# A change to a kernel

A Trainium2 kernel in Tile. Each change is traced through the code before it is run; then its result is given, and at the end why.

## The inputs

From the reference program:

~~~python
D_MODEL = 1024
BATCH = 1
SEQ = 512
DEPTH = 1
GRID_W = 64
N_MEM = 256
HEAD_DIM = 64
MIX_WIDTH = D_MODEL
POOL_WIDTH = MIX_WIDTH // 4
POOL_WINDOWS = (2, 4, 8, 16)
POOL_GROUP = POOL_WIDTH // len(POOL_WINDOWS)
MLSTM_WIDTH = MIX_WIDTH // 4
MLSTM_HEADS = MLSTM_WIDTH // HEAD_DIM
MLSTM_CHUNK = 128
MLSTM_CONV = 5
ATTN_Q_WIDTH = MIX_WIDTH // 2
ATTN_Q_HEADS = ATTN_Q_WIDTH // HEAD_DIM
ATTN_KV_HEADS = ATTN_Q_HEADS // 4
ATTN_KV_WIDTH = ATTN_KV_HEADS * HEAD_DIM
Q_BLOCK = 128
ROPE_THETA = 10000.0
IN_SPLITS = (POOL_WIDTH, MLSTM_WIDTH, MLSTM_WIDTH, MLSTM_WIDTH, MLSTM_WIDTH,
             2 * MLSTM_HEADS, 2 * MLSTM_HEADS, ATTN_Q_WIDTH, ATTN_KV_WIDTH, ATTN_KV_WIDTH)
IN_COLS = sum(IN_SPLITS)
CA_HEADS = 4
CA_WIDTH = D_MODEL // 2
CA_HEAD_DIM = CA_WIDTH // CA_HEADS
N_EXPERTS = 16
EC_CAPACITY_FACTOR = 2
D_FF_EXPERT = 2 * D_MODEL
EPS = 1e-6
F32 = jnp.float32
CTX_LEN = 256
MLA_HEADS = 8
MLA_NOPE = 64
MLA_ROPE = 32
MLA_V = 64
Q_LORA = 256
KV_LORA = 128
def setup_inputs(seed=0):
    out = dict(first_inputs(seed))
    for name, value in second_inputs(seed + 1).items():
        if name != "x":
            out[name + "_2"] = value
    return out
def setup_inputs(seed=0):
    import zlib
    import numpy as np
    out = dict(_drawn_inputs(seed))
    spreads = {}
    factors = {'mlstm_norm_g': 3.433,
     'q_norm_g': 8.0,
     'k_norm_g': 8.0,
     'norm_mem_g': 5.406,
     'ctx_2': 5.752,
     'b_mod_2': 8.0,
     'norm_g_2': 8.0,
     'g_cq_2': 8.0,
     'w_uq_2': 5.453,
     'g_ckv_2': 8.0,
     'rpb_2': 55.545}
    for name, (base, spread) in spreads.items():
        noise = np.random.default_rng([zlib.crc32(name.encode()), seed]).standard_normal(out[name].shape)
        drawn = base * np.exp(spread * noise) if base else spread * noise
        out[name] = jnp.asarray(drawn.astype(out[name].dtype))
    for name, factor in factors.items():
        out[name] = (out[name] * factor).astype(out[name].dtype)
    return out
~~~

## The kernel

This version passes the check below. Parts that the changes do not touch are left out, as marked.

~~~python
import math
from contextlib import ExitStack
import concourse.bass as bass
import concourse.tile as tile
from concourse import mybir
from concourse._compat import with_exitstack
F32 = mybir.dt.float32
F32R = mybir.dt.float32r
BF = mybir.dt.bfloat16
I32 = mybir.dt.int32
AF = mybir.ActivationFunctionType
OP = mybir.AluOpType
# ... lines 13 to 32 left out
PXE=1
NW_=9
# ... lines 35 to 49 left out
P3W=2
P3H=6
P3L=2
EPS = 1e-6
ORDER = ("s0 O0 o0 O1 n0 o1 s1 o2 s2 t0 O2 n1 O3 t1 o3 n3 n2 t3 f3 q0 t2 c1 c0 q1 f1 f2 v0 c3 c2 W1 W0 v1 f0 "
         "w0 w1 a0 W2 a1 b0 w2 d0 b1 W3 d1 a2 w3 b2 a3 d2 b3 d3")
C_ID, C_TRG, C_TRI, C_ONE, C_SEL = 0, 128, 256, 384, 385
NSEL = 44
C_BM = C_SEL + NSEL
# ... lines 59 to 66 stand in the diff
@with_exitstack
def body(ctx, tc, a, stop=None, dump=None):
    nc = tc.nc
    V, S, G, T = nc.vector, nc.scalar, nc.gpsimd, nc.tensor
    dump = dump or (lambda name, ap: None)
    uid = [0]
    def nm(p):
        uid[0] += 1
        return f"{p}{uid[0]}"
    class Pool:
        def __init__(self, name, side, sizes):
            self.cm = ExitStack()
            self.p = self.cm.enter_context(tc.tile_pool(name=name, bufs=1, side=side, reuse_waits="tile"))
            ctx.enter_context(self.cm)
            self.sizes = sizes
        def __call__(self, tag, shape, dt=F32, name=None):
            return self.p.tile(list(shape), dt, name=nm(name or tag), tag=tag, bufs=self.sizes[tag])
        def close(self):
            self.cm.close()
    con = ctx.enter_context(tc.tile_pool(name="con", bufs=1, side="left"))
    sm = ctx.enter_context(tc.tile_pool(name="sm", bufs=3, side="left"))
    ptn = ctx.enter_context(tc.tile_pool(name="ptn", bufs=1, space=bass.MemoryType.PSUM, reuse_waits="tile"))
    PS = {}
    def psum(**tags):
# ... lines 91 to 94 left out
        PS["pool"] = cm.enter_context(
            tc.tile_pool(name=nm("psum"), bufs=1, space=bass.MemoryType.PSUM, reuse_waits="tile"))
        ctx.enter_context(cm)
        PS.update(tags)
    def ps(shape=(128, 512), dt=F32, tag="ps"):
        if tag == "tn":
            return ptn.tile(list(shape), dt, name=nm("ps"), tag=tag, bufs=2)
        return PS["pool"].tile(list(shape), dt, name=nm("ps"), tag=tag, bufs=PS[tag])
    def mm(out, l, r, st, sp):
        T.matmul(out, l, r, start=st, stop=sp)
    def mm3(out, L, R, st, sp):
        T.matmul(out, L[0], R[0], start=st, stop=False)
        T.matmul(out, L[0], R[1], start=False, stop=False)
        T.matmul(out, L[1], R[0], start=False, stop=sp)
    def evac_hl(hi, lo, p):
        S.activation(hi, p, AF.Copy)
        V.tensor_sub(lo, p, hi.bitcast(F32))
    def tsl(t):
        return slice(t * 128, (t + 1) * 128)
    def rsqrt(ss, n, w, name, keep=None):
        v = rs_tile(w, name, "v")
        V.tensor_scalar(v, ss, 1.0 / n, EPS, op0=OP.mult, op1=OP.add)
        return rsqrt_of(v, w, name, keep)
    def rs_tile(w, name, n):
        return sm.tile([128, w], F32, name=nm(name + n), tag=f"rs{n}{w}", bufs={6: 1, 8: 1, 16: 2}.get(w, 3))
# ... lines 120 to 126 left out
        for _ in range(3):
# ... lines 128 to 134 left out
    class HL:
# ... lines 136 to 139 left out
        def buf(self, i):
            if self.h[i] is None:
                self.h[i] = self.pool(self.tag, [128, self.per, self.n], F32R, self.name + "h")
                tag = self.last if self.last and i == len(self.l) - 1 else self.tag
                self.l[i] = self.pool(tag, [128, self.per, self.n], F32R, self.name + "l")
            return self.h[i], self.l[i]
# ... lines 146 to 149 left out
        def blk(self, i, j0, j1, s):
            h, l = self.buf(i)
            return h[:, j0:j1, s], l[:, j0:j1, s]
    class WStream:
        def __init__(self, pool, specs, pools, loads=3, raw="w4", part="h4"):
# ... lines 155 to 160 left out
        def load(self, upto):
            while self.nl < min(upto, len(self.specs)):
                src, k0, nk, c0, n, _ = self.specs[self.nl]
                cs = c0 if isinstance(c0, tuple) else ((c0, n),)
                w = self.pool(self.raw_t, [128, nk, sum(m for _, m in cs)], F32, "w")
                o = 0
                for c, m in cs:
                    nc.sync.dma_start(
                        w[:, :, o:o + m],
                        src[k0 * 128:(k0 + nk) * 128, c:c + m].rearrange("(k p) c -> p k c", p=128))
                    o += m
                self.raw[self.nl] = w
                self.nl += 1
# ... lines 174 to 190 left out
        def get(self, i):
            self.split(i + 1)
            return self.parts[i]
# ... lines 194 to 196 left out
        def ahead(self, upto):
            self.split(upto)
            self.load(upto + self.loads)
    def transpose_hl(src, dst, t, tag="tn"):
# ... lines 201 to 207 left out
    def sumsq(src, junk):
        ss = sm.tile([128, 1], F32, name=nm("ss"), tag="ss1")
        S.activation(junk, src, AF.Square, accum_out=ss)
        return ss
    def rms_tok(pool, src, grow, tag="b4"):
        o = pool(tag, [128, 1024], F32, "xn")
        r = rsqrt(sumsq(src, o), 1024, 1, "rn")
        V.scalar_tensor_tensor(o, src, r, grow, op0=OP.mult, op1=OP.mult)
# ... lines 216 to 226 left out
    class Filler:
# ... lines 228 to 230 left out
        def add(self, g):
# ... lines 232 to 241 left out
    def rows(dst, c0, n, eng=None):
        (eng or nc.gpsimd).dma_start(dst, a["rows"][0:1, c0:c0 + n].to_broadcast([128, n]))
# ... lines 244 to 248 left out
    cst = con.tile([128, NCST], F32, name="cst")
    cols = con.tile([128, NCOL], F32, name="cols")
    w_in = a["w_in"][0]
    nc.scalar.dma_start(cst[:, :C_ID + 128], a["cst"][:, :C_ID + 128])
    ident = cst[:, C_ID:C_ID + 128]
# ... lines 254 to 257 left out
    mrow = con.tile([128, R_NMEM - R_QG], F32, name="mrow")
    V.memset(csil[:, 0:1], 0.0)
    S.activation(csil[:, 0:1], csil[:, 0:1], AF.Tanh)
    psum(pp=4, mo=1, pl=1)
    mid = Pool("mid", "right", {"b8": 3, "r8": 1, "m8": 1})
# ... lines 263 to 271 left out
    specs = [(src, k0, 4, c, n, None) for src, c, n in blocks for k0 in (0, 4)]
# ... lines 273 to 301 left out
    def tok_block(w, n, act, nt=4, nk=8, ak0=0, tag="pp"):
        per = 2 if n <= 256 else 1
        for t in range(nt):
            if t % per == 0:
                p = ps(tag=tag)
            pv = p[:, (t % per) * n:(t % per) * n + n]
# ... lines 308 to 322 left out
                p = ps(tag="pp")
# ... lines 324 to 345 left out
    for n, (o, sc) in (("k", (R_KG - R_QG, 1.0)), ("q", (0, 0.125))):
# ... lines 347 to 353 left out
    def head_norm_rope(src, nh, tab, dst):
# ... lines 355 to 358 left out
        ss = sm.tile([128, 4 * nh], F32, name=nm("hss"), tag=f"hss{nh}", bufs=nh // 2)
# ... lines 360 to 406 left out
    gts = con.tile([128, 4, 16], F32, name="gts")
# ... lines 408 to 421 left out
            p = ps(tag="pp")
# ... lines 423 to 434 left out
        for t, _, p in tok_block(w, 264, hn):
# ... lines 436 to 451 left out
        V.tensor_tensor(t1, t1, f, op=OP.min)
        S.activation(t1, t1, AF.Exp)
        S.activation(t1, t1, AF.Ln, bias=1.0)
        V.scalar_tensor_tensor(lf, f, 0.0, t1, op0=OP.min, op1=OP.subtract)
# ... lines 456 to 499 left out
        S.activation(thr, thr, AF.Exp, scale=-1.0)
# ... lines 501 to 511 left out
            p = ps(tag="pp")
# ... lines 513 to 536 left out
    def side_sig():
        for m in range(4):
            sg = pi("b2", [128, 512], F32, "sg")
# ... lines 540 to 544 left out
        S.activation(og, og, AF.Tanh, scale=0.5)
        cc = cols[:, G_C:G_C + 16]
        S.activation(csil, cc, AF.Tanh, scale=0.5)
        V.scalar_tensor_tensor(csil, csil, 1.0, cc, op0=OP.add, op1=OP.mult)
# ... lines 549 to 559 left out
        for _ in g:
            pass
    pi.close()
    psum(sc=2, po=1, ms=2, pp=1)
# ... lines 564 to 568 left out
        p = ps((128, 256), tag="pp")
        for hf in range(2):
# ... lines 571 to 584 left out
    def attn():
# ... lines 586 to 598 left out
        def scores(u):
            t, pr = units[u]
            pp = [ps(tag="sc"), ps(tag="sc")]
# ... lines 602 to 619 left out
        def turn(u):
            out = []
            for hf in range(2):
                pp = ps((128, 4, 128), tag="tn")
# ... lines 624 to 632 left out
        def pv(u):
# ... lines 634 to 636 left out
            kv = pr // 2
# ... lines 638 to 657 left out
    def mlstm():
        hs = pB("hs", [128, 4, 4, 64], F32, "hs")
        A = {}
        def scores(h):
            hr = slice((h % 2) * 64, (h % 2) * 64 + 64)
            Ds = [pB("d2", [128, 640], F32, "D") for _ in range(4)]
            for d in range(2):
# ... lines 665 to 667 left out
                for s in range(4):
# ... lines 669 to 671 left out
                    else:
                        S.activation(Ds[s][:, nf:], z[:, :640 - nf], AF.Exp, scale=-1.0,
                                     bias=atok[:, s, 32 + h:33 + h])
            for s in range(4):
# ... lines 676 to 680 left out
                G.affine_select(D[:, 0:128], D[:, 0:128], pattern=[[1, 128]], compare_op=OP.is_ge, fill=0.0,
                                base=0, channel_multiplier=-1)
# ... lines 683 to 688 left out
        def values(h):
            hh = hs[:, :, h]
            t2 = pB("mt", [128, 4, 64], F32, "t2")
            for d in range(2):
                p = ps(tag="ms")
                order = range(4) if d == 0 else range(3, -1, -1)
# ... lines 695 to 703 left out
                p2 = ps(tag="ms")[:, :260].rearrange("p (t c) -> p t c", t=4)
# ... lines 705 to 714 left out
            ss = sm.tile([128, 4], F32, name=nm("mss"), tag="mss")
# ... lines 716 to 736 left out
    ga, gm, gd = attn(), mlstm(), modul()
# ... lines 738 to 743 left out
        for _ in g:
            pass
    if stop == "attn":
        for k in range(8):
            dump(f"yh{k}", yT(k)[0].bitcast(F32))
            dump(f"yl{k}", yT(k)[1].bitcast(F32))
        dump("mk", mk.rearrange("p a b -> p (a b)"))
        dump("mv", mv.rearrange("p a b -> p (a b)"))
        dump("thr", thr.rearrange("p a b -> p (a b)"))
        return
    pB.close()
    pa.close()
    psum(**P1P)
    NW, NW1, NT = NW_, 4, 12
    ring = [f"w{r}" for r in range(NW)]
    pools_e = {"x": Pool("pe1x", "right", {r: 1 for r in ring[1:NW1]})}
    def slot(r, shape, name):
        return pools_e["z" if r >= NW1 else "x"](ring[r], shape, F32, name)
# ... lines 762 to 773 stand in the diff
                w = mid(("r8", "m8")[j], [128, 2, 1024], F32, "we")
                nc.sync.dma_start(w, src[:, 2 * j:2 * j + 2])
# ... lines 776 to 788 stand in the diff
        def __call__(self, tag, shape, dt, name):
            if self.n % 4 == 0:
# ... lines 791 to 797 stand in the diff
    grow = pb("e4", [128, 1024], F32, "grow")
    rows(grow, R_NMEM, 1024)
    def out_rows(t, act, w0, cs):
        for c in cs:
            p = ps()
            for i in range(2):
                h, l = ws.get(w0 + 2 * c + i)
                for k in range(4):
                    mm3(p[:, 256 * i:256 * i + 256], act(k), (h[:, k], l[:, k]), k == 0, k == 3)
            xs = x[:, t, 512 * c:512 * c + 512]
            V.tensor_add(xs, xs, p)
    h2T = [HL(mid, "b8", 8, 8, 256, "h2T", r) for r in ("r8", None)]
# ... lines 810 to 812 left out
    def mem_turn(t):
        transpose_hl(nx.pop(t), h2T[t // 2], t % 2, TN[t])
# ... lines 815 to 827 left out
        m = sm.tile([128, 4], F32, name=nm("mm"), tag="mm4")
# ... lines 829 to 874 left out
        for j0 in (0, 4):
# ... lines 876 to 887 left out
        p = ps(tag="pp")
# ... lines 889 to 900 left out
        V.tensor_scalar(av, av, e, None, op0=OP.mult)
# ... lines 902 to 904 left out
    steps = dict(
        s=lambda i: ws.ahead(splits[i]), o=lambda t: out_rows(t, lambda k: yT(k, tsl(t)), W_O0, (0,)),
        O=lambda t: out_rows(t, lambda k: yT(k, tsl(t)), W_O0, (1,)), n=mem_norm,
        t=mem_turn, q=mem_q, c=mem_scores, v=mem_out, w=lambda t: mem_wo(t, (0,)), W=lambda t: mem_wo(t, (1,)), f=lambda i: wx.first(i, i + 1), a=router_turn, b=router_aff, d=router_norm)
    for v in ORDER.split():
        steps[v[0]](int(v[1]))
    if stop == "aff":
        dump("mrow", mrow)
        dump("x2", x.rearrange("p a b -> p (a b)"))
        for i in range(2):
            dump(f"xn3{i}", xn3[i].rearrange("p a b -> p (a b)"))
        dump("aff", aff.rearrange("p a b -> p (a b)"))
        return
    pb.close()
    pw.close()
    psum(gu=3, dn=1, sc=2)
    p2 = Pool("p2", "left", {"b2": PB2, "xe": PXE})
    pools_e["z"] = Pool("pe2", "right", {r: 1 for r in ring[NW1:]})
    for r in range(NW1, NW):
# ... lines 924 to 929 stand in the diff
    work = [p2("b2", [48, 256], F32, "work") for _ in range(2)]
    V.tensor_copy(work[0], p[:48, :256])
    best = p2("b2", [48, 64], F32, "best")
    bidx = p2("b2", [48, 64], mybir.dt.uint32, "bidx")
    for r in range(8):
        c = slice(8 * r, 8 * r + 8)
        src, dst = work[r % 2], work[1 - r % 2]
        V.max(best[:, c], src)
        V.max_index(bidx[:, c], best[:, c], src)
        if r < 7:
            V.match_replace(dst, best[:, c], src, -1.0)
    both = p2("b2", [48, 2, 2, 64], F32, "both")
    G.memset(both, 0.0)
    for h in range(2):
        r = slice(32 * h, 32 * h + 16)
        twice = lambda v: v[r, None, ::1 - 2 * h].to_broadcast([16, 2, 64])
        V.tensor_copy(both[r, 0], twice(best))
        V.tensor_scalar(both[r, 1], twice(bidx), 256.0 * h, None, op0=OP.add)
    p = ps((128, 2, 64), tag="tn")
    for i in range(2):
        T.transpose(p[:, i, :48], both[:, i].rearrange("p a b -> p (a b)"), ident[:48, :48])
    gate = con.tile([128, 16], F32, name="gate")
    tokc = con.tile([128, 2, 8], F32, name="tokc")
    g2, t2 = (p2("b2", [128, 2, 16], F32, "halves") for _ in range(2))
    ge = sm.tile([128, 16], F32, name="ge", bufs=1)
    S.activation(t2, p[:, 1].rearrange("p (h e) -> p h e", e=32)[:, :, :16], AF.Copy)
    V.tensor_copy(g2, p[:, 0].rearrange("p (h e) -> p h e", e=32)[:, :, :16])
    V.tensor_tensor(ge, g2[:, 0], g2[:, 1], op=OP.is_ge)
    V.tensor_sub(t2[:, 0], t2[:, 0], t2[:, 1])
    V.tensor_mul(t2[:, 0], t2[:, 0], ge)
    td = [t2[:, h].rearrange("p (q e) -> p e q", e=2) for h in range(2)]
    V.tensor_add(tokc[0:64], td[0][0:64], td[1][0:64])
# ... lines 962 to 975 stand in the diff
        ot = p2("b2", [128, 4, 128], F32, "otT")
        S.activation(ot, p, AF.Copy)
        xe = XE[q] = p2("xe", [128, 8, 128], F32, "xe")
        for g in range(8 // n):
            p = ps((128, n, 128), tag="tn")
            for j in range(n):
                k = n * g + j
                for t in range(4):
                    mm(p[:, j], xn3[t // 2][:, t % 2, k * 128:(k + 1) * 128], ot[:, t], t == 0, t == 3)
            gc = cols[:, G_FFN + n * g:G_FFN + n * g + n]
            if n == 1 and g % 2:
                S.activation(xe[:, g], p[:, 0], AF.Copy, scale=gc)
            else:
                V.tensor_mul(xe[:, n * g:n * g + n], p, gc[:, :, None].to_broadcast([128, n, 128]))
# ... lines 990 to 996 stand in the diff
                mm(p, ot[d][:, tsl(t)], y[:, 2 * d], True, False)
                mm(p, ot[d][:, tsl(t)], y[:, 2 * d + 1], False, True)
                xs = x[:, t, 512 * d:512 * d + 512]
                V.tensor_add(xs, xs, p)
            yield
    def run(g, n=99):
        for _ in range(n):
            if next(g, 0) == 0:
# ... lines 1005 to 1021 stand in the diff
        def act(pg, pu):
            h = p2("b2", [128, 512], F32, "hid")
            S.activation(h, pg, AF.Silu)
            V.tensor_mul(h, h, pu)
            return h
        def turn(h):
            p = ps((128, 4, 128), tag="tn")
            for j in range(4):
                T.transpose(p[:, j], h[:, tsl(j)], ident)
            hT = p2("b2", [128, 4, 128], F32, "hT")
            S.activation(hT, p, AF.Copy)
            return hT
# ... lines 1034 to 1047 stand in the diff
        mid_a(1)
        pg = up(2)
        h0 = turn(h0)
        h1 = act(pg, up(3))
        mid_b(0)
        p = ps(tag="dn")
        down(0, h0, p)
        h1 = turn(h1)
        mid_b(1)
        down(1, h1, p)
        if i == 0:
            Y[q] = mid("b8", [128, 4, 512], F32R, "y")
        for d in range(2):
            r = slice(64 * (d ^ i), 64 * (d ^ i) + 64)
            g = gate[r, e:e + 1]
            S.activation(Y[q][r, 2 * d], p[r], AF.Copy, scale=g)
            V.scalar_tensor_tensor(Y[q][r, 2 * d + 1], p[r], g, Y[q][r, 2 * d].bitcast(F32),
# ... lines 1065 to 1122 stand in the diff
    sc = iter(())
    ga = iter(())
    for e in range(NEX):
        q, i = divmod(e, 2)
        if i == 0:
            if q:
                sc = scatter(q - 1)
            expert(e, lambda n: run(sc, 1 + 3 * n), lambda n: None, lambda: run(first, 1))
        elif q < 7:
# ... lines 1132 to 1139 stand in the diff
    run(scatter(7))
    if stop == "x3":
        dump("x3", x.rearrange("p a b -> p (a b)"))
        return
# ... lines 1144 to 1150 stand in the diff
    specs += blk(160, 1)
    specs += [(a["w_uq_2"][0], 0, 2, 384 * i, 384, None) for i in range(2)]
    specs += [(w_ukv, 0, 1, 512, 512, None), (w_ukv, 0, 1, 0, 512, "u2")]
    X_KB, X_UQ, X_UV, X_UK = 4, 6, 8, 9
    X_G, X_O, X = {}, {}, {}
    def gate_specs(i, n):
        X_G[i, n] = len(specs)
        return blk((2976, 4000)[n] + 256 * i, 1)
    def add_specs(order):
        nonlocal specs
        for v in order.split():
            if v[0] == "G":
# ... lines 1163 to 1166 left out
            else:
                X[v] = len(specs)
                specs += blk(*{"K": (416, 1), "Q": (1952, 2), "V": (672, 2), "A": (1440, 2), "B": (2464, 2)}[v])
# ... lines 1170 to 1175 left out
        specs += [(a["w_ob_2"][0], 0, 4, 256 * i, 256, None)]
    X_OUT = len(specs)
    specs += [(a["w_out_2"][0], k, 4, 256 * i, 256, "b8" if i == 3 else None) for i in range(4) for k in (0, 4)]
    pools3 = {}
    w3 = WStream(p3, specs, pools3, loads=P3L)
    def gated(i, w):
        if i >= X_OUT:
            c = specs[i][3]
# ... lines 1184 to 1203 stand in the diff
        ss = sm.tile([128, 2, 2], F32, name=nm("fss"), tag="fss", bufs=2)
        for i in range(2):
            xt = x[:, 2 * q + i]
            S.activation(h[:, i], xt, AF.Square, accum_out=ss[:, 0, i:i + 1])
            V.tensor_mul(xt, xt, cx["g"][:, 1])
            S.activation(h[:, i], xt, AF.Square, accum_out=ss[:, 1, i:i + 1])
        v = rs_tile(4, "fn", "v")
        V.tensor_scalar(v[:, 0:2], ss[:, 0], 1.0 / 1024, EPS, op0=OP.mult, op1=OP.add)
        V.tensor_scalar(ss[:, 0], v[:, 0:2], EPS, None, op0=OP.mult)
        V.scalar_tensor_tensor(v[:, 2:4], ss[:, 1], 1.0 / 1024, ss[:, 0], op0=OP.mult, op1=OP.add)
# ... lines 1214 to 1222 stand in the diff
        h = hn2[t // 2][:, t % 2]
        for i in range(2):
# ... lines 1225 to 1250 stand in the diff
    pools_e["x"].close()
    mid.close()
    p3m = Pool("p3m", "left", {"b8": 3, "b2": 4, "b3": 4})
    pm = pools3["u2"] = Pool("pm", "right", {"kr": 3, "kt": MKT, "P": MP, "PT": MPT, "b12": 1, "u2": 2, "qt": MQT, "q1": MQ1})
    rope2 = pm("q1", [128, 2, 4, 32], F32, "rope2")
    nc.gpsimd.dma_start(rope2, a["rope2"])
    tck = p3m("b8", [128, 6, 160], F32, "tck")
    tcq = p3m("b8", [128, 4, 256], F32, "tcq")
# ... lines 1259 to 1280 stand in the diff
        S.activation(junk, pp[t][:, 160:416], AF.Square, accum_out=ssq[:, t:t + 1])
        V.tensor_copy(tck[:, t], pp[t][:, :160])
        S.activation(tcq[:, t], pp[t][:, 160:416], AF.Copy)
    rq = rsqrt(ssq, 256, 4, "rcq")
    V.tensor_mul(tcq, tcq, rq[:, :, None].to_broadcast([128, 4, 256]))
    rk = rsqrt(ssk, 128, 6, "rck")
    V.tensor_mul(tck[:, :, :128], tck[:, :, :128], rk[:, :, None].to_broadcast([128, 6, 128]))
    def hl_gain(h, l, p, g):
        S.activation(h, p, AF.Copy, scale=g)
        V.scalar_tensor_tensor(l, p, g, h.bitcast(F32), op0=OP.mult, op1=OP.subtract)
    def rope_2d(v):
        nh = v.shape[2]
        tmp = pm("q1", [128, 4, nh, 32], F32, "rt")
        for s in range(2):
            for e in range(2):
                i, j = 16 * s + 8 * e, 16 * s + 8 * (1 - e)
                G.tensor_mul(tmp[:, :, :, i:i + 8], v[:, :, :, j:j + 8],
# ... lines 1298 to 1315 left out
            p = ps(tag="pp")
# ... lines 1317 to 1340 left out
        p = ps(tag="pp")
# ... lines 1342 to 1348 left out
    def tok_fill(x0, dst, scale=1.0):
# ... lines 1350 to 1378 left out
    def latent():
# ... lines 1380 to 1401 left out
            p = ps((128, 1024), tag="sc")[:, :768]
# ... lines 1403 to 1422 left out
        def pv(n):
            pr, t, _ = subs[n]
# ... lines 1425 to 1485 left out
    parts = [[p3m("b8", [128, 4, 512], F32R, n) for n in ("oh", "ol")]]
# ... lines 1487 to 1495 left out
        p = ps((128, 4, 128), tag="sc")
# ... lines 1497 to 1508 left out
    def near():
# ... lines 1510 to 1512 left out
        def bias(b, pr):
# ... lines 1514 to 1523 left out
        def queries(u):
            b, pr = units[u]
            q2 = pn("b1", [128, 2, 2, 64], F32, "q2")
            src = qb[b][:, 128 * pr:128 * pr + 128].rearrange("p (h d) -> p h d", h=2)
# ... lines 1528 to 1542 left out
                p = ps(tag="sc")
# ... lines 1544 to 1565 left out
        def pv(u):
# ... lines 1567 to 1624 left out
    psum(pp=6)
    pf = Pool("pf", "right", {"b8": PFB, "b2": PF2})
    gout = p3("b4", [128, 1024], F32, "gout")
    for c in range(2):
        p = ps((128, 2, 256), tag="pp")
        for hf in range(2):
            r = C_SEL + 32 * hf + 2 * (4 + c)
            mm(p[:, hf], cst[:, r:r + 1].to_broadcast([128, 128]), mrow, True, True)
        S.activation(gout[:, 512 * c:512 * c + 512], p.rearrange("p a b -> p (a b)"), AF.Copy, scale=0.5)
    parts.append([pf("b8", [128, 4, 512], F32R, n) for n in ("oh", "ol")])
    for m in range(4):
        G.tensor_mul(obT[:, m], obT[:, m], zbT[m])
        evac_hl(parts[1][0][:, m], parts[1][1][:, m], obT[:, m])
    ymT = HL(pf, "b8", 4, 8, 512, "ymT")
    for i in range(4):
        if i == GI:
            gates((3, 1), lambda: p3m("b3", [128, 512], F32, "sg"), "pp")
        out_proj(i, 1, "pp")
# ... lines 1643 to 1651 stand in the diff
        for k in range(8):
            dump(f"yh{k}", ymT(k)[0].bitcast(F32))
        for n, v in zip(("oh", "ol"), parts[1]):
            dump(n, v.rearrange("p a b -> p (a b)").bitcast(F32))
        return
    pools3["b8"] = pf
    gfin = p3("b4", [128, 1024], F32, "gfin")
    rows(gfin, R_FIN2, 1024)
    ss = sm.tile([128, 3, 4], F32, name="oss", bufs=1)
    def add_out(t, n, p, c, q=None):
        V.tensor_add(x[:, t:t + n, c], x[:, t:t + n, c], p)
        if q is not None:
            o = pf("b2", [128, 512], F32, "o")[:, :c.stop - c.start]
            S.activation(o, x[:, t, c], AF.Square, accum_out=ss[:, q, t:t + 1])
    for i in range(2):
        w = w3.pair(X_OUT + 2 * i)
        for t0, nt, p in tok_block(w, 256, ymT):
            add_out(t0, 2, p, slice(256 * i, 256 * i + 256))
            w3.ahead(X_OUT + 2 * i + 2 + t0 // 2)
    c = slice(0, 512)
    for t in range(4):
        o = pf("b2", [128, 512], F32, "o")
        S.activation(o, x[:, t, c], AF.Square, accum_out=ss[:, 0, t:t + 1])
        G.tensor_mul(x[:, t, c], x[:, t, c], gfin[:, c])
    w = [w3.pair(X_OUT + 4 + 2 * i) for i in range(2)]
    for t in range(4):
        for i in range(2):
            p = ps(tag="pp")[:, :256]
            for k in range(8):
                mm3(p, ymT(k, tsl(t)), w[i](k), k == 0, k == 7)
            add_out(t, 1, p[:, None], slice(512 + 256 * i, 768 + 256 * i), 1 + i)
        V.tensor_add(ss[:, 0, t:t + 1], ss[:, 0, t:t + 1], ss[:, 1, t:t + 1])
        V.tensor_add(ss[:, 0, t:t + 1], ss[:, 0, t:t + 1], ss[:, 2, t:t + 1])
# ... lines 1685 to 1692 stand in the diff
    i = np.arange(128)
    cst[:, C_ID:C_ID + 128] = np.eye(128)
    cst[:, C_TRG:C_TRG + 128] = i[:, None] >= i[None, :]
    cst[:, C_TRI:C_TRI + 128] = i[:, None] <= i[None, :]
    cst[:, C_ONE] = 1
    cst[:, C_SEL:C_BM] = (i[:, None] % 64) == np.arange(NSEL)[None]
    cst[:, C_SUM:] = (i[:, None] % 32) == np.arange(16)[None]
    cst[:6, C_BM:C_SUM] = np.arange(6)[:, None] == np.arange(32)[None] // 2
    t = np.arange(512)
    f = np.float32(10000.0) ** (-np.arange(16, dtype=np.float32) / np.float32(16))
    ang = np.concatenate([(t // 64).astype(np.float32)[:, None] * f,
                          (t % 64).astype(np.float32)[:, None] * f], 1).astype(np.float32)
    cs = np.repeat(np.cos(ang), 2, axis=1)
    sn = np.repeat(np.sin(ang), 2, axis=1)
    sn[:, 0::2] *= -1
    rope1 = np.stack([cs, sn]).reshape(2, 4, 128, 64).transpose(2, 0, 1, 3)
# ... lines 1709 to 1716 left out
    for g, win in enumerate((2, 4, 8, 16)):
        n = np.minimum(t + win // 2, 512) - np.maximum(t - win // 2, 0)
        inv[(g % 2) * 64:(g % 2) * 64 + 64, g // 2] = 1.0 / n
    q, k = np.arange(128), np.arange(256)
    qc, kc = 8 * (q // 64) + q % 8, 8 * (k // 64 - 1) + k % 8
    mask = np.zeros((128, 3, 256), np.float32)
    for m, c0 in enumerate((0, 16, 48)):
        d = c0 + kc[None] - np.clip(c0 + qc - 8, 0, 48)[:, None]
        mask[:, m] = np.where((d >= 0) & (d < 16) & (c0 + kc >= 0) & (c0 + kc < 64), 0.0, -1e30)
    return {"mask": mask, "invw": inv, "cst": cst, "rope2": np.ascontiguousarray(rope2, dtype=np.float32), "rope1": np.ascontiguousarray(rope1, dtype=np.float32)}
def layout(inp):
    import numpy as np
    A = {k: np.asarray(v) for k, v in inp.items()}
    def col(v):
        return v.reshape(-1, 128).T
    conv = A["mlstm_conv_w"][0].reshape(5, 4, 128).transpose(2, 1, 0).reshape(128, 20)
# ... lines 1733 to 1739 stand in the diff
        A["norm_mix_g"][0], A["mlstm_gate_b"][0], A["mlstm_norm_g"][0], qg, sw(qg), kg, sw(kg),
        A["norm_mem_g"][0], A["norm_ffn_g"][0], A["final_norm_g"], A["norm_g_2"][0],
        bm, A["final_g_2"]])[None]
# ... lines 1743 to 1754 stand in the diff
    dr = (k % 64) // 8 - (q % 64) // 8 + 7
    dc = np.clip(8 * (k // 64 - 1) + k % 8 - 8 * (q // 64) - q % 8 + 15, 0, 30)
    out["bias"] = np.ascontiguousarray(A["rpb_2"][0][:, dr, dc].transpose(1, 0, 2))
    out["cols"] = np.ascontiguousarray(cols)
    out["rows"] = np.ascontiguousarray(rows)
    out.update(consts())
    return out
def kernel(**inputs):
# ... lines 1763 to 1776 left out
~~~

## The check

Each version is built for the chip and then run in the instruction-level simulator with its race detector on. The run must end, and the outputs must be finite and agree with the reference within bounds. A version can fail by a data race, a semaphore race, a deadlock, NaN or inf, wrong values, a read of memory that it has not written, or a refusal by the build. The simulator fills memory that was never written with NaN and refuses most reads of bytes that still belong to an earlier tile. Tile gives a tile its slot at its first write; tiles of one tag take their slots in the order in which the code first writes them, while other ready work may be reordered; a deadlock over slots is found when the kernel is built. The race detector takes semaphore waits and drains, with what follows from them, as order. Queue order serves between TensorE's matmuls and transposes, except in the row-tile case below; on another engine it does not order a compute instruction's write after an earlier compute instruction's read, whatever the distance. It also counts as data races, when nothing orders them, two engines on one PSUM bank and 32-partition quadrant, reads included; two matmuls from different row tiles of one tiling mode into one bank and quadrant; and two Pool instructions in which different Q7 cores both read or both write the same 16 partitions, the cores being counted from each operand's start partition. A wait on an engine's compute instruction covers its earlier compute instructions. Most reads of SBUF or PSUM bytes last written under another tensor's name are refused, padding included.

## Change 1, to the kernel above

~~~diff
--- before.py
+++ after.py
@@ -59,8 +59,8 @@
 C_SUM = C_BM + 32
 NCST = C_SUM + 16
 G_POOL, G_CONV, G_GCQ, G_GCKV = 0, 2, 22, 24
-G_C, G_FFN = 25, 41
-NCOL = 49
+G_C, G_FFN, G_2 = 25, 41, 49
+NCOL = 57
 R_MIX, R_GB, R_MN, R_QG, R_QGS, R_KG, R_KGS = 0, 1024, 1040, 1296, 1360, 1424, 1488
 R_NMEM, R_NFFN, R_FIN, R_G2, R_BM, R_FIN2 = 1552, 2576, 3600, 4624, 5648, 8720
 NROW = 9744
@@ -762,12 +762,16 @@
     class Raw:
         def __init__(self, specs):
             self.specs, self.tiles, self.nl = specs, {}, NW
+            self.slot = {i: (i + 2) % NW for i in range(NW)}
         def fetch(self, i):
-            r, src = (i - len(self.specs)) % NW, self.specs[i]
+            r, src = self.slot[i], self.specs[i]
             if r:
                 w = slot(r, [128, 4, 1024], "we")
-                nc.sync.dma_start(w, src)
-                self.tiles[i] = [w[:, k] for k in range(4)]
+                if len(src.shape) == 2:
+                    nc.sync.dma_start(w.rearrange("p a b -> p (a b)")[:, :src.shape[1]], src)
+                else:
+                    nc.sync.dma_start(w, src)
+                self.tiles[i] = w
                 return
             self.tiles[i] = []
             for j in range(2):
@@ -776,13 +780,17 @@
                 self.tiles[i] += [w[:, 0], w[:, 1]]
         def first(self, r0, r1):
             for r in range(r0, r1):
-                self.fetch((r + len(self.specs)) % NW)
-        def load(self, upto):
-            while self.nl < min(upto, len(self.specs)):
+                self.fetch((r - 2) % NW)
+        def use(self, i):
+            return self.tiles.pop(i)
+        def rows(self, i):
+            w = self.use(i)
+            return w if isinstance(w, list) else [w[:, k] for k in range(4)]
+        def done(self, i):
+            if self.nl < len(self.specs):
+                self.slot[self.nl] = self.slot[i]
                 self.fetch(self.nl)
                 self.nl += 1
-        def use(self, i):
-            return self.tiles.pop(i)
     class QParts:
         def __init__(self):
             self.n, self.t = 0, None
@@ -791,7 +799,11 @@
                 self.t = pools_e["x"](ring[1 + self.n // 4], [128, 4] + shape[1:], dt, name)
             self.n += 1
             return self.t[:, (self.n - 1) % 4]
-    wx = Raw([a["expert_w"][e, i] for e in range(16) for i in range(NT)])
+    CE, NC = 10, 4
+    flat = lambda v: v.rearrange("p a b -> p (a b)")
+    wx = Raw([a["expert_w"][e, i] for e in range(CE) for i in range(NT)]
+             + [flat(a["ctx_2"]), flat(a["ctx_kr"]), flat(a["ctx_kv"][0]), flat(a["ctx_kv"][1])]
+             + [a["expert_w"][e, i] for e in range(CE, 16) for i in range(NT)])
     pb = Pool("pb", "right", {"l4": 4, "e4": 6, "b2": 4})
     pools["q4"] = QParts()
     rw = cst[:, C_TRG:C_TRG + 256].rearrange("p (k c) -> p k c", k=8)
@@ -924,6 +936,12 @@
         slot(r, [128, 4, 1024], "first")
     for r in FO:
         wx.first(r, r + 1)
+    dram = ctx.enter_context(tc.tile_pool(name="dram", bufs=1, space=bass.MemoryType.DRAM))
+    xo = dram.tile([4, 128, 1024], F32, name="xo")
+    nc.gpsimd.dma_start(xo.rearrange("t p d -> p t d"), x)
+    xv = xo.rearrange("t p d -> (t p) d").rearrange("(r b c) d -> b r c d", r=8, c=8)
+    for b in range(8):
+        nc.gpsimd.dma_start(x[64 * (b % 2):64 * (b % 2) + 64, b // 2], xv[b])
     p = ps(tag="tn")
     for j in range(2):
         T.transpose(p[:48, tsl(j)], aff[:, j], ident)
@@ -962,14 +980,16 @@
     V.tensor_add(tokc[64:128], td[0][64:128, ::-1], td[1][64:128, ::-1])
     V.tensor_max(gate, g2[:, 0], g2[:, 1])
     iota = p2("b2", [128, 512], F32, "iota")
+    iotb = p2("b2", [128, 512], F32, "iotb")
     G.iota(iota, pattern=[[1, 512]], base=0, channel_multiplier=0, allow_small_or_imprecise_dtypes=True)
+    G.iota(iotb, pattern=[[8, 8], [64, 8], [1, 8]], base=0, channel_multiplier=0, allow_small_or_imprecise_dtypes=True)
     XE, Y = {}, {}
-    def pick(q, i):
+    def pick(q, i, order):
         o = p2("b2", [128, 512], F32R, "ot")
-        V.tensor_scalar(o, iota, tokc[:, i, q:q + 1], None, op0=OP.is_equal)
+        V.tensor_scalar(o, order, tokc[:, i, q:q + 1], None, op0=OP.is_equal)
         return o
     def gather(q, n=4):
-        o = pick(q, 0)
+        o = pick(q, 0, iota)
         p = ps((128, 4, 128), tag="tn")
         for t in range(4):
             T.transpose(p[:, t], o[:, tsl(t)].bitcast(F32), ident)
@@ -990,7 +1010,7 @@
             yield
     def scatter(q):
         y = Y.pop(q)
-        ot = [pick(q, i) for i in range(2)]
+        ot = [pick(q, i, iotb) for i in range(2)]
         for t in range(4):
             for d in range(2):
                 p = ps(tag="sc")
@@ -1005,17 +1025,17 @@
                 return
     def expert(e, mid_a, mid_b, half):
         q, i = divmod(e, 2)
-        w0 = NT * e
+        w0 = NT * e + (NC if e >= CE else 0)
         def up(j):
             p = ps(tag="gu")
             for k in range(8):
                 if k % 4 == 0:
-                    w = wx.use(w0 + 2 * j + k // 4)
+                    w = wx.rows(w0 + 2 * j + k // 4)
                 for t in range(2):
                     mm(p[64 * t:64 * t + 64], XE[q][:, k, 64 * i:64 * i + 64],
                        w[k % 4][:, 512 * t:512 * t + 512], k == 0, k == 7)
                 if k % 4 == 3:
-                    wx.load(w0 + 2 * j + k // 4 + 1 + NW)
+                    wx.done(w0 + 2 * j + k // 4)
                 if j == 0 and k % GN == GN - 1:
                     half()
             return p
@@ -1034,14 +1054,14 @@
         def down(c, hT, p):
             for k in range(8):
                 if k % 4 == 0:
-                    w = wx.use(w0 + 8 + 2 * c + k // 4)
+                    w = wx.rows(w0 + 8 + 2 * c + k // 4)
                 t, j = divmod(k, 4)
                 for d in range(2):
                     r = 64 * (d ^ i)
                     mm(p[r:r + 64], hT[:, j, 64 * t:64 * t + 64], w[k % 4][:, 512 * d:512 * d + 512],
                        c == 0 and k == 0, c == 1 and k == 7)
                 if k % 4 == 3:
-                    wx.load(w0 + 8 + 2 * c + k // 4 + 1 + NW)
+                    wx.done(w0 + 8 + 2 * c + k // 4)
         pg = up(0)
         mid_a(0)
         h0 = act(pg, up(1))
@@ -1065,58 +1085,86 @@
                                    op0=OP.mult, op1=OP.subtract)
     w_in2 = a["w_in_2"][0]
     cx = {}
-    def mod_rows(ab, v):
-        for i in range(2):
-            for c in range(2):
-                p = ps((128, 2, 256), tag="sc")
-                for hf in range(2):
-                    r = C_SEL + 32 * hf + 2 * (2 * i + c) + v
-                    mm(p[:, hf], cst[:, r:r + 1].to_broadcast([128, 128]), mrow, True, True)
-                d = ab[:, i, 512 * c:512 * c + 512]
-                p = p.rearrange("p a b -> p (a b)")
-                if i == 0:
-                    S.activation(d, p, AF.Copy)
-                else:
-                    V.scalar_tensor_tensor(d, p, 1.0, cx["g"][:, 0, 512 * c:512 * c + 512],
-                                           op0=OP.add, op1=OP.mult)
-    def mod_norm(src, ab, out):
-        ss = sm.tile([128, 1], F32, name=nm("ss"), tag="ss1")
-        S.activation(out, src, AF.Square, accum_out=ss)
-        r = rsqrt(ss, 1024, 1, "mn")
-        V.scalar_tensor_tensor(out, src, r, ab[:, 1], op0=OP.mult, op1=OP.mult)
-        G.tensor_add(out, out, ab[:, 0])
-    def context():
-        ctx_t = mid("b8", [128, 2, 1024], F32, "ctx")
-        nc.sync.dma_start(ctx_t, a["ctx_2"][0].rearrange("(t p) d -> p t d", p=128))
-        ga = slot(1, [128, 4, 1024], "gg")
-        cx["g"], cx["ab"] = ga[:, 0:2], ga[:, 2:4]
-        rows(cx["g"][:, 0], R_G2, 1024)
-        rows(cx["g"][:, 1], R_FIN, 1024)
-        cx["kv"] = []
-        for k in range(4):
-            if k % 2 == 0:
-                w4 = slot(2 + k // 2, [128, 4, 1024], "wkv")
-            w = w4[:, 2 * (k % 2):2 * (k % 2) + 2]
-            nc.sync.dma_start(w, w_in2[256 * k:256 * k + 256, 160:1184].rearrange("(k p) c -> p k c", p=128))
-            cx["kv"].append(w)
-        yield 1
-        abc = mid("b8", [128, 2, 1024], F32, "abc")
-        mod_rows(abc, 1)
-        mod_rows(cx["ab"], 0)
-        yield 1
-        hc = cx["hc"] = mid("r8", [128, 8, 256], F32, "hc")
-        xn = mid("m8", [128, 2, 1024], F32, "xc")
+    mcol = gts.rearrange("p a b -> p (a b)")[:, 0:32].rearrange("p (v i k) -> p v i k", v=2, i=2)
+    def mod_cols():
+        p = ps((128, 2, 64), tag="sc")
+        for s in range(2):
+            mm(p[:, s, :40], mrow[:, tsl(s)], cst[:, C_SEL:C_SEL + 40], True, True)
+        pv = p.rearrange("p s (h x) -> p s h x", h=2)
+        for v in range(2):
+            for i in range(2):
+                d = mcol[:, v, i].rearrange("p (c h s) -> p s h c", c=2, h=2)
+                src = pv[:, :, :, 4 * i + v:4 * i + v + 3:2]
+                for s in range(2):
+                    if i == 0:
+                        V.tensor_copy(d[:, s], src[:, s])
+                    else:
+                        g = cols[:, G_2:G_2 + 8].rearrange("p (c h s) -> p s h c", c=2, h=2)
+                        V.scalar_tensor_tensor(d[:, s], src[:, s], 1.0, g[:, s], op0=OP.add, op1=OP.mult)
+    cxd = dram.tile([128, 2, 1024], F32, name="cxd")
+    crd = dram.tile([128, 2, 160], F32, name="crd")
+    def ctx_norm():
+        mod_cols()
+        w = cx["w"] = wx.use(NT * CE)
+        c, hc = w[:, 0:2], w[:, 2:4].rearrange("p a b -> p (a b)").rearrange("p (k n) -> p k n", k=8)
         for t in range(2):
-            mod_norm(ctx_t[:, t], abc, xn[:, t])
-        yield 1
+            r = rsqrt(sumsq(c[:, t], w[:, 2 + t]), 1024, 1, "cr")
+            S.activation(c[:, t], c[:, t], AF.Copy, scale=r)
         for t in range(2):
             for j0 in (0, 4):
                 p = ps((128, 4, 128), tag="tn")
                 for j in range(4):
-                    T.transpose(p[:, j], xn[:, t, (j0 + j) * 128:(j0 + j + 1) * 128], ident)
-                S.activation(hc[:, j0:j0 + 4, tsl(t)], p, AF.Copy)
-        w = cx["kr"] = mid("m8", [128, 8, 160], F32, "wkr")
-        nc.gpsimd.dma_start(w, w_in2[:, 0:160].rearrange("(k p) c -> p k c", p=128))
+                    T.transpose(p[:, j], c[:, t, (j0 + j) * 128:(j0 + j + 1) * 128], ident)
+                for j in range(4):
+                    k = j0 + j
+                    V.tensor_scalar(hc[:, k, tsl(t)], p[:, j], mcol[:, 1, 1, k:k + 1], mcol[:, 1, 0, k:k + 1],
+                                    op0=OP.mult, op1=OP.add)
+        cx["c"], cx["hc"] = c, hc
+    def ctx_proj():
+        c, hc = cx["c"], cx["hc"]
+        for i in range(2):
+            w = wx.use(NT * CE + 2 + i).rearrange("p a b -> p (a b)").rearrange("p (k c) -> p k c", k=8)
+            for t in range(2):
+                p = ps(tag="sc")
+                for k in range(8):
+                    mm(p, hc[:, k, tsl(t)], w[:, k], k == 0, k == 7)
+                S.activation(c[:, t, 512 * i:512 * i + 512], p, AF.Copy)
+            wx.done(NT * CE + 2 + i)
+        w = wx.use(NT * CE + 1).rearrange("p a b -> p (a b)")
+        wk = w[:, :1280].rearrange("p (k c) -> p k c", k=8)
+        kr = w[:, 2048:2368].rearrange("p (t c) -> p t c", t=2)
+        for t in range(2):
+            p = ps(tag="sc")
+            for k in range(8):
+                mm(p[:, :160], hc[:, k, tsl(t)], wk[:, k], k == 0, k == 7)
+            S.activation(kr[:, t], p[:, :160], AF.Copy)
+        nc.gpsimd.dma_start(crd, kr)
+        wx.done(NT * CE + 1)
+        nc.gpsimd.dma_start(cxd, c)
+        wx.done(NT * CE)
+    def before():
+        ga = slot(1, [128, 4, 1024], "gg")
+        cx["g"], cx["a"] = ga[:, 0:2], ga[:, 2]
+        rows(cx["g"][:, 0], R_G2, 1024)
+        rows(cx["g"][:, 1], R_FIN, 1024)
+        w = slot(2, [128, 8, 416], "wlat")
+        nc.sync.dma_start(w, a["w_lat"])
+        yield 1
+        for c in range(2):
+            p = ps((128, 2, 256), tag="sc")
+            for hf in range(2):
+                r = C_SEL + 32 * hf + 2 * (2 + c)
+                mm(p[:, hf], cst[:, r:r + 1].to_broadcast([128, 128]), mrow, True, True)
+            V.scalar_tensor_tensor(cx["a"][:, 512 * c:512 * c + 512], p.rearrange("p a b -> p (a b)"), 1.0,
+                                   cx["g"][:, 0, 512 * c:512 * c + 512], op0=OP.add, op1=OP.mult)
+        yield 1
+        h = pools_e["x"](ring[3], [128, 8, 416], F32R, "wlh")
+        l = [mid(v, [128, 4, 416], F32R, "wll") for v in ("r8", "m8")]
+        cx["lat"] = [(h[:, 2 * u:2 * u + 2], l[u // 2][:, 2 * (u % 2):2 * (u % 2) + 2]) for u in range(4)]
+        for u, (hu, lu) in enumerate(cx["lat"]):
+            wu = w[:, 2 * u:2 * u + 2]
+            S.activation(hu, wu, AF.Copy)
+            V.tensor_sub(lu, wu, hu.bitcast(F32))
         yield 1
     first = gather(0, GN)
     run(first, 1)
@@ -1132,8 +1180,11 @@
             ga = gather(q + 1)
             expert(e, lambda n: run(ga, 1), lambda n: run(ga, 1), lambda: None)
         else:
-            ga = context()
+            ga = before()
             expert(e, lambda n: None, lambda n: run(ga, 2), lambda: None)
+        if e == CE - 1:
+            ctx_norm()
+            ctx_proj()
     if NEX < 16 or stop == "x3":
         dump("x3", x.rearrange("p a b -> p (a b)"))
         return
@@ -1144,7 +1195,7 @@
     pools_e["z"].close()
     p2.close()
     psum(**CPS)
-    p3 = Pool("p3", "left", {"b8": 4, "w4": P3W, "h4": P3H, "b4": 2, "ck": 1})
+    p3 = Pool("p3", "left", {"b8": 4, "w4": P3W, "h4": P3H, "b4": 2})
     w_ukv = a["w_ukv_2"]
     blk = lambda c0, n: [(w_in2, k, 4, c0 + 256 * i, 256, None) for i in range(n) for k in (0, 4)]
     specs = [(w_in2, k, 2, ((0, 160), (1184, 256)), 0, None) for k in (0, 2, 4, 6)]
@@ -1184,20 +1235,13 @@
             (V if GV else G).tensor_mul(w, w, gout[:, None, c:c + 256].to_broadcast([128, 4, 256]))
     w3.prepare = gated
     hT = HL(p3, "b8", 4, 8, 512, "hT")
-    ckr = p3("ck", [128, 2, 160], F32, "ckr")
     ckb = p3("b4", [128, 2, 512], F32, "ckb")
     cvb = p3("b4", [128, 2, 512], F32, "cvb")
-    def ctx_proj(t):
-        act = lambda k: cx["hc"][:, k, tsl(t)]
-        for i, dst in enumerate((ckb, cvb)):
-            p = ps(tag="cx")
-            for k in range(8):
-                mm(p, act(k), cx["kv"][k // 2][:, k % 2, 512 * i:512 * i + 512], k == 0, k == 7)
-            S.activation(dst[:, t], p, AF.Copy)
-        p = ps(tag="cx")
-        for k in range(8):
-            mm(p[:, :160], act(k), cx["kr"][:, k], k == 0, k == 7)
-        S.activation(ckr[:, t], p[:, :160], AF.Copy)
+    nc.gpsimd.dma_start(ckb, cxd[:, :, 0:512])
+    nc.gpsimd.dma_start(cvb, cxd[:, :, 512:1024])
+    for u in range(4):
+        w3.parts[u] = cx["lat"][u]
+    w3.nl = w3.ns = 4
     hn2 = {}
     def fin_norm(q):
         h = hn2[q] = mid("b8", [128, 2, 1024], F32, "h")
@@ -1214,9 +1258,7 @@
         r = rsqrt_of(v, 4, "fn")
         r, rr = r[:, 0:2], r[:, 2:4]
         for i in range(2):
-            V.scalar_tensor_tensor(h[:, i], x[:, 2 * q + i], rr[:, i:i + 1], cx["ab"][:, 1],
-                                   op0=OP.mult, op1=OP.mult)
-            (G if i else V).tensor_add(h[:, i], h[:, i], cx["ab"][:, 0])
+            V.scalar_tensor_tensor(h[:, i], x[:, 2 * q + i], rr[:, i:i + 1], cx["a"], op0=OP.mult, op1=OP.mult)
         for i in range(2):
             S.activation(x[:, 2 * q + i], x[:, 2 * q + i], AF.Copy, scale=r[:, i:i + 1])
     def fin_turn(t):
@@ -1225,26 +1267,28 @@
             p = ps((128, 4, 128), tag="tn")
             for j in range(4):
                 T.transpose(p[:, j], h[:, (4 * i + j) * 128:(4 * i + j + 1) * 128], ident)
-            hh, hl = hT.buf(i)
-            for r in range(2):
-                src = p[:, :, 64 * r:64 * r + 64].rearrange("p k (b c) -> p k b c", c=8)
-                d = [v.rearrange("p k (b r c) -> p k b r c", r=8, c=8)[:, :, :, 2 * t + r] for v in (hh, hl)]
-                evac_hl(d[0], d[1], src)
+            hh, hl = hT.blk(i, 0, 4, tsl(t))
+            for j in range(4):
+                b = mcol[:, 0, 0, 4 * i + j:4 * i + j + 1]
+                S.activation(hh[:, j], p[:, j], AF.Identity, bias=b)
+                V.scalar_tensor_tensor(hl[:, j], p[:, j], b, hh[:, j].bitcast(F32), op0=OP.add, op1=OP.subtract)
+    pp = [ps(tag="pp") for _ in range(4)]
     for q in range(2):
         fin_norm(q)
     for t in range(4):
         fin_turn(t)
-    for t in range(2):
-        ctx_proj(t)
-    xd = ctx.enter_context(tc.tile_pool(name="dram", bufs=1, space=bass.MemoryType.DRAM)).tile(
-        [128, 4, 1024], F32, name="xd")
+        for u in range(4):
+            h, l = w3.get(u)
+            for k in range(2):
+                mm3(pp[t][:, :416], hT(2 * u + k, tsl(t)), (h[:, k], l[:, k]), u + k == 0, u == 3 and k == 1)
+    w3.ahead(6)
+    xd = dram.tile([128, 4, 1024], F32, name="xd")
     nc.scalar.dma_start(xd, x)
     if stop == "h":
         dump("xb", x.rearrange("p a b -> p (a b)"))
         for k in range(8):
             dump(f"hh{k}", hT(k)[0].bitcast(F32))
             dump(f"hl{k}", hT(k)[1].bitcast(F32))
-        dump("ckr", ckr.rearrange("p a b -> p (a b)"))
         dump("ckb", ckb.rearrange("p a b -> p (a b)"))
         dump("cvb", cvb.rearrange("p a b -> p (a b)"))
         return
@@ -1259,22 +1303,15 @@
     ssk = sm.tile([128, 6], F32, name="ssk", bufs=1)
     ssq = sm.tile([128, 4], F32, name="ssq", bufs=1)
     junk = pm("P", [128, 256], F32, "junk")
-    G.tensor_copy(tck[:, 4:6], ckr)
+    nc.gpsimd.dma_start(tck[:, 4:6], crd)
     for t in range(2):
-        S.activation(junk[:, :128], ckr[:, t, :128], AF.Square, accum_out=ssk[:, 4 + t:5 + t])
+        S.activation(junk[:, :128], tck[:, 4 + t, :128], AF.Square, accum_out=ssk[:, 4 + t:5 + t])
     kb = x[:, :, 0:512].rearrange("p t (h d) -> p t h d", h=8)
     CT = "cx" if "cx" in PS else "pp"
     def keys_b(i, x0, tag):
         for t0, nt, p in tok_block(w3.pair(x0), 256, hT, tag=tag):
             S.activation(kb[:, t0:t0 + nt, 4 * i:4 * i + 4], p.rearrange("p t (h d) -> p t h d", h=4), AF.Copy)
             w3.ahead(x0 + 2 + t0 // 2)
-    pp = [ps(tag="pp") for _ in range(4)]
-    for u in range(4):
-        h, l = w3.get(u)
-        for t in range(4):
-            for k in range(2):
-                mm3(pp[t][:, :416], hT(2 * u + k, tsl(t)), (h[:, k], l[:, k]), u + k == 0, u == 3 and k == 1)
-        w3.ahead(u + 2)
     keys_b(0, X_KB, CT)
     for t in range(4):
         S.activation(junk[:, :128], pp[t][:, 0:128], AF.Square, accum_out=ssk[:, t:t + 1])
@@ -1643,9 +1680,7 @@
         sg = sgs[i, 0] + sgs[i, 1]
         for m in range(2):
             G.tensor_add(sg[m], sg[m], sg[2 + m])
-            src = sg[m].rearrange("p (b r c) -> p b r c", r=8, c=8)
-            d = [v.rearrange("p (r b c) -> p b r c", r=8, c=8) for v in ymT(2 * i + m)]
-            evac_hl(d[0], d[1], src)
+            evac_hl(*ymT(2 * i + m), sg[m])
         if i == 1:
             nc.sync.dma_start(x, xd)
     if stop == "ym":
@@ -1685,8 +1720,9 @@
         r = rsqrt(ss[:, 0, t:t + 1], 1024, 1, "on")
         S.activation(x[:, t, :512], x[:, t, :512], AF.Copy, scale=r)
         V.scalar_tensor_tensor(x[:, t, 512:], x[:, t, 512:], r, gfin[:, 512:], op0=OP.mult, op1=OP.mult)
-        nc.scalar.dma_start(a["out"][0, tsl(t), :512], x[:, t, :512])
-        nc.sync.dma_start(a["out"][0, tsl(t), 512:], x[:, t, 512:])
+        for b in range(2):
+            o = a["out"][0].rearrange("(r b c) d -> b r c d", r=8, c=8)[2 * t + b]
+            (nc.scalar, nc.sync)[b].dma_start(o, x[64 * b:64 * b + 64, t])
 def consts():
     import numpy as np
     cst = np.zeros((128, NCST), np.float32)
@@ -1733,7 +1769,7 @@
     bm = A["b_mod_2"][0]
     cols = np.concatenate([
         col(A["pool_scale"][0]), conv, col(A["g_cq_2"][0]), col(A["g_ckv_2"][0]),
-        col(A["c_2"][0]), col(A["c_ctx_2"]), col(A["norm_ffn_g"][0])], axis=1)
+        col(A["c_2"][0]), col(A["c_ctx_2"]), col(A["norm_ffn_g"][0]), col(A["norm_g_2"][0])], axis=1)
     sw = lambda g: g.reshape(-1, 2)[:, ::-1].reshape(-1)
     qg, kg = A["q_norm_g"][0], A["k_norm_g"][0]
     rows = np.concatenate([
@@ -1743,12 +1779,17 @@
     assert cols.shape[1] == NCOL and rows.shape[1] == NROW
     out = {k: A[k] for k in (
         "x", "mem", "w_in", "pool_w", "w_out", "ca_wq", "ca_wkv", "ca_wo", "router_w",
-        "ctx_2", "w_mod_2", "w_in_2", "w_uq_2", "w_ukv_2",
+        "w_mod_2", "w_in_2", "w_uq_2", "w_ukv_2",
         "w_oa_2", "w_ob_2", "w_out_2")}
     gu = A["expert_w_gu"][0].reshape(16, 2, 4, 128, 2, 2, 1024).transpose(0, 5, 4, 1, 3, 2, 6)
     dn = A["expert_w_down"][0].reshape(16, 4, 4, 128, 1024).transpose(0, 1, 3, 2, 4)
     out["expert_w"] = np.concatenate([gu.reshape(16, 8, 128, 4096), dn.reshape(16, 4, 128, 4096)], axis=1)
     out["expert_w"] = out["expert_w"].reshape(16, 12, 128, 4, 1024)
+    w2 = A["w_in_2"][0].reshape(8, 128, -1).transpose(1, 0, 2)
+    out["ctx_2"] = A["ctx_2"][0].reshape(2, 128, 1024).transpose(1, 0, 2)
+    out["ctx_kv"] = np.stack([w2[:, :, 160:672], w2[:, :, 672:1184]])
+    out["ctx_kr"] = w2[:, :, 0:160]
+    out["w_lat"] = np.concatenate([w2[:, :, 0:160], w2[:, :, 1184:1440]], axis=2)
     u = A["w_ukv_2"][0].reshape(128, 8, 2, 64).transpose(0, 2, 1, 3)
     out["w_ukv_2"] = np.ascontiguousarray(u.reshape(128, 1024))
     q, k = np.arange(128)[:, None], np.arange(256)[None]
~~~

### Trace

1. Inventory, in diff order.
- `cols` gains 8 columns, `G_2` = 49, `NCOL` = 57.
- `Raw` gets a `slot` map plus `rows` and `done`, and accepts 2-D sources.
- `wx` gets four context items at index 120.
- `xo` goes to DRAM and `x` is reloaded permuted.
- `iotb` joins tag b2, and `pick` takes an order.
- `expert` offsets `w0` by NC.
- `mod_cols`, `ctx_norm`, `ctx_proj` and `before` replace `context`.
- Tag `ck` goes, and `ckb`/`cvb` come from `cxd`.
- The latent weights are preset in `w3.parts`.
- The shift moves into `fin_turn`, and the `pp` matmuls move up.
- `tck[:, 4:6]` comes from `crd`.
- `ymT` evacuation and the output DMA change order.
- The host layout adds `w_lat`, `ctx_kv` and `ctx_kr`.

2. Columns. The sum is 2+20+2+1+8+8+8 = 49, and `norm_g_2` fills 49..56. The concatenation has 57, equal to `NCOL`, so the assert holds.

3. Does the initial slot map match the rings? There are 196 items and `slot[i] = (i + 2) % 9`. `first` fetches `(r - 2) % 9`: r=0 gives 7, r=1 gives 8, r=2 gives 0, r=8 gives 6. Each maps back to r. The ring tiles are written at the same code points as before, only with other sources. `FO` is left out, but it served a full set of rings before and the bijection keeps it full.

4. A middle trip. Experts 0 to 9 call `done(0..119)`, so `nl` = 129. Items 120..123 sit in slots 5, 6, 7, 8. None is slot 0, where a list would be made and a 2-D source would break. Then:
- `done(122)` puts 129 in slot 7.
- `done(123)` puts 130 in slot 8.
- `done(121)` puts 131 in slot 6.
- `done(120)` puts 132 in slot 5.

Expert 10 starts at 120+4 = 124 (slot 0), and `done(124)` fetches 133 into slot 0. Slot 0 then holds 133, 142, ..., 187, all expert items with 3-D sources.

5. The last trip. Expert 15 uses 184..195. Slots are 187:0, 188:1, 189:2, 190:3, 191:4, 192:7, 193:8, 194:6, 195:5. `before` writes slots 1 and 2 in `mid_b(0)`, after `up(3)` has consumed 191. `mid_b(1)` writes ring 3 and `r8`/`m8`, whose holders 190 and 187 are already used. Three yields against two runs of 2 exhaust the generator. No slot wait points forward.

6. Reordering `x`. `xo` is written by DMA from `x`, then eight loads write `x`. Queue order would not cover a DMA reading another's writes, but `xo` and `x` are Tile tensors, so completion waits are generated for RAW and WAR. Position 64b+8r+c receives token 64r+8b+c. For b=3, the target is partitions 64..127 of t=1, positions 192..255, which agrees. The shapes are [64,1024] against [8,8,1024] with equal element order; whether the builder's DMA accepts unequal ranks is not printed. The SBUF side steps partitions in dim 0 only, so the rule the Trainium skill gives in "DMA: Bandwidth & Descriptors" holds.

7. `iotb` pattern [[8,8],[64,8],[1,8]] gives 8b+64r+c at 64b+8r+c, which is the token there. `scatter` therefore adds to permuted rows, while `gather` uses natural `iota` against the unpermuted `xn3`. Both sides agree.

8. Does another permanent b2 tile starve the tag?
- Setup: `work` twice, `best` and `bidx` make four, before the iotas exist.
- Even expert: two iotas, two scatter `ot` and one `hid` make 5. Scatter ends within `mid_a(1)`, whose total is 1+4 steps.
- Odd expert: two iotas with `otT` and `hid`, later with `hT` and `hid`, make 4. `turn(h1)` follows `down(0)`, so it is again 4.

`PB2` is left out. Five or more is enough; four would have served the old version and would now make `hid` wait for the scatter. This stays open.

9. `mod_cols`. The output is out[x, n] = Σ mrow[p, 128s+x]·sel[p, n], with n = 32h+4i+2c+v at most 39, inside the 40 written. The feature is 512c+256h+128s+x, so k = 4c+2h+s, exactly "(c h s)". The slice `4i+v : 4i+v+3 : 2` takes the two c. The second `start` clears bits, not data, as the Trainium skill's PSUM page states, so the first half survives. `gts` has 64 floats, 32 are used, and no printed later line uses it otherwise.

10. `ctx_norm`. The item is [128,2048] in `w[:, 0:2]`. Square writes junk into `w[:, 2+t]`, so nothing unwritten is read. `hc` reuses those bytes under the same tile after the Squares. The `tensor_scalar` scalars are [128,1] of one dtype, with out [128,128]. Version v=1 is the context vector and i=1 the gain, as the removed `mod_rows` had them.

11. `ctx_proj`. Weights are viewed as [128,8,512]. K goes to c columns 0:512 and V to 512:1024, after every transpose of `c`. `kr` occupies 2048..2367 of the tile, beyond the loaded 1280, and is written by ACT before the DMA. `done(121)` and `done(120)` refill behind those DMAs through the tile releases. DRAM tiles `crd` and `cxd` are later loaded whole or by column halves.

12. Latent weights. `w_lat` has 160+256 = 416 columns. h takes 13312 B of a 16384 B ring; each l takes 6656 B of 8192 B. `w3.nl = w3.ns = 4` skips specs 0..3. Item assignment needs `parts` to accept keys; its creation is left out, while `get` indexes it. The last reads, the `pp` matmuls, now precede `pools_e["x"].close()` and `mid.close()`. `ahead(6)` loads only to 8, before spec 9 needs pool `pm`.

13. `fin_turn`. `hT.blk(i, 0, 4, tsl(t))` gives [128,4,128]. hh = Identity(p+b), lo = (p+b)−hh, with b for v=0, i=0 at k=4i+j. `cx["a"]` is (1+scale)·g, and the shift is no longer in rows, so it is added once. ACT and VectorE reads of one PSUM bank are serialised by Tile. Position order matches the old (b r c) layout, so keys and `rope2` are unaffected.

14. `pp`: four tiles as before in the same PSUM set, one group each, start at u=0,k=0 and stop at u=3,k=1.

15. The tail. `sg` is already (b r c), `x` and `xd` are too, so direct evacuation agrees. Output t, b writes tokens of block 2t+b from partitions 64b..64b+63. Both column halves are finished first, because the DMA reads both and Tile waits.

16. Weighing. Every index and order that can be computed agrees. What stays open rests on unseen lines: `PB2`, the type of `parts`, DMA rank matching, and the 3-D iota onto a 2-D tile. The riskiest new access is the context work inside the weight ring. It is closed by `self.slot[self.nl] = self.slot[i]` together with `w0 = NT * e + (NC if e >= CE else 0)`. A pass is expected; a slot deadlock or a build refusal would come next.

Verdict before the run: it passes the check (chance of passing: 79 in 100).

### Result

The version passed the check. It also gave the right result on a Trainium2 chip.

## Why change 1 passed

A near version read memory that it had not written, or went out of bounds:

~~~text
RuntimeError: Attempt to read data for sbuf tensor hTh1372_7808 (id: 908) accessed memory that's potentially conflicting with
  - ot1344_7694 (line 83, id: 894)
~~~

From that version to this one (the hunks that bear on the fault; 6 others are left out):

~~~diff
--- before.py
+++ after.py
@@ -1260,12 +1267,10 @@
             p = ps((128, 4, 128), tag="tn")
             for j in range(4):
-                T.transpose(p[:, j].rearrange("p (b r c) -> p r b c", r=2, c=8),
-                            h[:, (4 * i + j) * 128:(4 * i + j + 1) * 128], ident)
+                T.transpose(p[:, j], h[:, (4 * i + j) * 128:(4 * i + j + 1) * 128], ident)
+            hh, hl = hT.blk(i, 0, 4, tsl(t))
             for j in range(4):
                 b = mcol[:, 0, 0, 4 * i + j:4 * i + j + 1]
-                src = p[:, j].rearrange("p (b x) -> p b x", b=8)
-                hh, hl = [v[:, j].rearrange("p (b x) -> p b x", b=8)[:, :, 16 * t:16 * t + 16] for v in hT.buf(i)]
-                S.activation(hh, src, AF.Identity, bias=b)
-                V.scalar_tensor_tensor(hl, src, b, hh.bitcast(F32), op0=OP.add, op1=OP.subtract)
+                S.activation(hh[:, j], p[:, j], AF.Identity, bias=b)
+                V.scalar_tensor_tensor(hl[:, j], p[:, j], b, hh[:, j].bitcast(F32), op0=OP.add, op1=OP.subtract)
     pp = [ps(tag="pp") for _ in range(4)]
     for q in range(2):
~~~

The risky place is the latent projection, now inside the loop over `t`. Right after `fin_turn(t)`, the matmuls read `hT(2 * u + k, tsl(t))`, 128 columns of all eight k rows, while later turns have not run. The kernel before the change wrote `hT` interleaved, but ran all four turns before its `pp` matmuls.

Now `hh, hl = hT.blk(i, 0, 4, tsl(t))`, for both `i`, writes exactly those columns. This is possible because `x` is already in block order, so the turn needs no permutation.

The near version kept the same loop but split each 512-column row into 8 blocks of 64 and wrote `16 * t:16 * t + 16` of each. After turn 0, columns 0..127 held only 0..15 and 64..79: 32 of 128. The other 96 were unwritten until later turns. The message names an `hTh` tile, the high half of `hT`, whose read met bytes of `ot1344`, a `p2` tile; `p2` was closed before left-side `p3` was opened. It does not name the instruction; likely it is a `pp` matmul at `t` = 0.

The deciding rule is the check's refusal to read bytes that still belong to an earlier tile. Tile orders accesses that exist and cannot supply a write that the code places after the read.

The trace in hindsight. The real place was only half closed. Step 13 noted that `hT.blk(i, 0, 4, tsl(t))` gives [128,4,128] and that the order matches the old layout. Step 14 checked the start and stop flags. Neither set the columns written by turn `t` against those read before turn `t + 1`, and step 16 named the weight ring as riskiest.

The ring numbers hold: `nl` = 129 after `done(119)`, items 120..123 in slots 5..8, and 187 in slot 0.

Steps 6, 8, 12 and 16 left doubts on unprinted lines or builder behaviour. The pass settles them for this version: `PB2` is enough, `parts` accepts the assignment, and the differently ranked DMAs and the 3-D iota pattern build.

To carry over. When a consumer loop is merged into the loop that fills its buffer, check for the first trip that the columns written so far cover every column read, especially if the writer permutes or interleaves them.
